# A change to a kernel

A Trainium2 kernel in raw Bass. Each change is traced through the code before it is run; then its result is given, and at the end why.

## The inputs

From the reference program:

~~~python
D_MODEL = 1024
BATCH = 1
SEQ = 512
DEPTH = 2
HEAD_DIM = 64
SWA_HEADS = 6
SWA_KV_HEADS = 2
SWA_GROUP = SWA_HEADS // SWA_KV_HEADS
WINDOW = 128
POOL_WINDOWS = (2, 4, 8, 16)
POOL_GROUP_DIM = 64
POOL_DIM = POOL_GROUP_DIM * len(POOL_WINDOWS)
MLA_HEADS = 6
Q_LORA = 256
KV_LORA = 128
QK_NOPE = 64
QK_ROPE = 32
V_HEAD = 64
QK_HEAD = QK_NOPE + QK_ROPE
ROPE_THETA = 10000.0
Q_BLOCK = 128
N_BUCKETS = 32
MAX_DISTANCE = 128
SWA_Q_DIM = SWA_HEADS * HEAD_DIM
SWA_KV_DIM = SWA_KV_HEADS * HEAD_DIM
MLA_OUT_DIM = MLA_HEADS * V_HEAD
IN_SPLITS = (SWA_Q_DIM, SWA_KV_DIM, SWA_KV_DIM, POOL_DIM, Q_LORA, KV_LORA, QK_ROPE)
IN_DIM = sum(IN_SPLITS)
MIX_DIM = SWA_Q_DIM + POOL_DIM + MLA_OUT_DIM
D_FF = -(-8 * D_MODEL // (3 * 256)) * 256
EPS = 1e-6
CHUNK = 64
MEM_LEN = 256
N_MIXERS = 2
N_A = (DEPTH + 1) // 2
N_B = DEPTH // 2
D_LRU = D_MODEL // 2
LRU_BLOCKS = 8
LRU_BLK = D_LRU // LRU_BLOCKS
CONV_WIDTH = 4
LRU_C = 8.0
FOX_HEADS = 8
FOX_HD = 64
XA_HEADS = 4
XA_HD = 128
def setup_inputs(seed=0):
    out = dict(first_inputs(seed))
    for name, value in second_inputs(seed + 1).items():
        if name != "x":
            out[name + "_2"] = value
    return out
def setup_inputs(seed=0):
    import zlib
    import numpy as np
    out = dict(_drawn_inputs(seed))
    spreads = {}
    factors = {'attn_norm': 3.745,
     'swa_q_gain': 8.0,
     'swa_k_gain': 8.0,
     'swa_sinks': 64.0,
     'pool_scale': 4.257,
     'mla_q_a_gain': 8.0,
     'mla_kv_a_gain': 8.0,
     'mla_q_nope_gain': 8.0,
     'mla_q_rope_gain': 8.0,
     'mla_k_nope_gain': 8.0,
     'mla_k_rope_gain': 8.0,
     'ffn_norm': 2.681,
     'norm_mix_2': 2.982,
     'norm_mem_2': 8.0,
     'xa_q_gain_2': 8.0,
     'xa_k_gain_2': 8.0,
     'b_rgate_2': 26.231,
     'b_igate_2': 27.16,
     'fox_q_gain_2': 22.379,
     'fox_k_gain_2': 24.426,
     'norm_mlp_2': 3.879,
     'conv_b_2': 3.029}
    for name, (base, spread) in spreads.items():
        noise = np.random.default_rng([zlib.crc32(name.encode()), seed]).standard_normal(out[name].shape)
        drawn = base * np.exp(spread * noise) if base else spread * noise
        out[name] = __import__('jax').numpy.asarray(drawn.astype(out[name].dtype))
    for name, factor in factors.items():
        out[name] = (out[name] * factor).astype(out[name].dtype)
    return out
~~~

## The kernel

This version passes the check below. Parts that the changes do not touch are left out, as marked.

~~~python
from contextlib import ExitStack
import numpy as np
import concourse.bass as bass
from concourse import mybir
F32 = mybir.dt.float32
F32R = mybir.dt.float32r
I32 = mybir.dt.int32
ALU = mybir.AluOpType
ACT = mybir.ActivationFunctionType
AX_X = mybir.AxisListType.X
P = 128
D = 1024
T = 512
KT = D // P
TB = T // P
M_MEM = 256
# ... lines 17 to 36 left out
def _columns():
# ... lines 38 to 44 left out
    for l in range(2):
# ... lines 46 to 57 left out
        take(f"mem{l}", 8)
# ... lines 59 to 85 left out
    def up(self, k=1):
        self.n += k
        return self.at()
# ... lines 89 to 91 left out
    def up(self):
        return self.count.at(self.u + 1)
# ... lines 94 to 110 left out
    before = [c.n for c in kept]
# ... lines 112 to 129 left out
class Mixer:
    def __init__(self, kind, name, heads, per_unit, rows, scale, tile0, group, kidx):
        self.kind, self.name, self.heads, self.per_unit = kind, name, heads, per_unit
        self.rows, self.scale, self.tile0, self.group, self.kidx = rows, scale, tile0, group, kidx
# ... lines 134 to 155 left out
    def tile(self, h):
        return self.tile0 + (h if self.name == "xa" else h // 2)
# ... lines 158 to 170 left out
SWA = Mixer("band", "swa", 6, 2, 64, 1.0, 0, 0, None)
# ... lines 172 to 174 left out
def build(nc, a):
    with ExitStack() as ctx:
# ... lines 177 to 186 left out
        x = view("x", X_AT, [KT, T])
        h = view("h", H_AT, [KT, 2, T], F32R)
# ... lines 189 to 223 left out
        def col(name, k=0):
            c = COLS[name] + k
            return vec[:, c:c + 1]
# ... lines 227 to 254 left out
        M_AT, O_AT = A_AT, A_AT + 32768
# ... lines 256 to 272 left out
        up = view("up", O_AT + 40960, [2, T])
# ... lines 274 to 276 left out
        memx = view("memx", M_AT, [KT, M_MEM])
        memh = view("memh", M_AT + 16384, [KT, 2, M_MEM], F32R)
# ... lines 279 to 327 left out
        h_hi_ready = sem("h_hi_ready")
# ... lines 329 to 350 left out
        def segments():
            for l, kind in enumerate(layers):
                j = l % 2
                if kind == "A":
# ... lines 355 to 357 left out
                    yield a["w_down_a"][j], 2 * KT, DOWN_A
                else:
                    yield (a["w_in_r"], N_IN_R, BLOCKS) if kind == "R" else (a["w_in_f"], N_IN_F, BLOCKS)
                    yield a["w_out_b"][j], N_OUT, BLOCKS
                    for half in range(2):
                        yield a["w_up"][j, half], HALF_B // 2, BLOCKS
                        yield a["w_down_b"][j, half], KT, BLOCKS
        block = ctx.enter_context(nc.Block())
        @block.sync
        def _(sp):
# ... lines 368 to 399 left out
            def side_loads(l, kind):
# ... lines 401 to 404 left out
                else:
                    sp.dma_start(memx[:, :, :], a["mem"].rearrange("(k p) t -> p k t", p=P)).then_inc(ld_mem, 16)
# ... lines 407 to 419 left out
            for l, kind in enumerate(layers):
# ... lines 421 to 431 left out
                if kind == "A":
                    bias_loads()
                    bk.close(USES_IN_A)
                    bk.close(SWA.uses())
# ... lines 436 to 464 left out
            for d in range(KT):
                sp.wait_ge(free[d % 2], bk.emptied(d % 2, d // 2))
                sp.dma_start(a["out"][d * P:(d + 1) * P, :], x[:, d, :]).then_inc(st_out, 16)
            sp.wait_ge(st_out, 16 * KT)
        @block.gpsimd
        def _(pool):
# ... lines 471 to 526 left out
            def tsc(out, in0, scale=1.0):
                pool.tensor_scalar(out, in0, scale, 1.0, ALU.mult, ALU.mult).then_inc(hi_done, 1)
                pool.wait_ge(hi_done, hi.up())
            def windows(l):
                pool.wait_ge(up_ready, l + 1)
                pool.wait_ge(ld_invc, 16 * (l + 1))
                def doubled(dst, src, rows, w):
                    tt(dst[rows, w:T], src[rows, w:T], src[rows, 0:T - w], ALU.add)
                    tsc(dst[rows, 0:w], src[rows, 0:w])
                every, high, low = slice(0, P), slice(64, P), slice(0, 64)
                for j in range(2):
# ... lines 538 to 548 left out
                    tsc(dpool[:, j, 0, :], t0)
                    tt(dpool[:, j, 1, :], t0, dpool[:, j, 0, :].bitcast(F32), ALU.subtract)
                    pool.sem_inc(pool_ready, 1)
            def mixed(rows, k, src=None):
# ... lines 553 to 555 left out
                tsc(act[rows, k, 0, :], src)
# ... lines 557 to 559 left out
            def prep(m, u):
                pool.wait_ge(hi_ready, qkh.up())
                s, sk = m.slot(u), m.kslot(u)
                q, n = m.qrows(), m.nkeys()
                tt(ql[s][q, :], t[q, 0, :], qh[s][q, :].bitcast(F32), ALU.subtract)
                for r, (k_hi, k_lo) in key_parts(m, u):
                    tt(k_lo[r, 0:n], t[r, 1, 0:n], k_hi[r, 0:n].bitcast(F32), ALU.subtract)
                pool.sem_inc(qk_ready, 1)
            def attention(m, nxt=None, chunk_at=None, recurrence=False, second_at=None, slot_done=None):
                prep(m, 1)
                for hd in range(m.heads + 2):
                    if m.starts(hd):
                        prep(m, m.starts(hd))
# ... lines 573 to 581 left out
                    if hd == m.heads and nxt:
                        prep(nxt, 0)
# ... lines 584 to 587 left out
            for l, kind in enumerate(layers):
# ... lines 589 to 591 left out
                if kind == "A":
                    bk.close(USES_IN_A)
                    prep(SWA, 0)
                    windows(l)
                    attention(SWA, MLA, 3)
                    attention(MLA, second_at=3, slot_done=7)
                elif kind == "R":
                    bk.close(USES_IN_R)
                    prep(XA, 0)
                    attention(XA, None, 2, True, second_at=4, slot_done=3)
                else:
                    bk.close(USES_IN_F)
                    prep(FOX, 0)
# ... lines 605 to 623 left out
        def _(pe):
# ... lines 625 to 649 left out
            def chunk():
                nonlocal g, fresh
                pe.wait_ge(w_ready, wr.up())
                g += 1
                fresh = True
                return (g - 1) % 2
            def tile(b, s, blk, n, v, wait=None, start=True, stop=True, off=0):
                for k in range(n):
                    if wait is not None:
                        pe.wait_ge(wait.sem, wait.up())
                    hi, lo = v(k + off, 0), v(k + off, 1)
                    last = passes(ps[b][:, 0:hi.shape[-1]], wh[s][:, blk + k, :], wl[s][:, blk + k, :],
                                  hi, lo, start and k == 0, stop and k == n - 1)
                return last
            def lead_pair(b0, b1, s):
                for j, b in enumerate((b0, b1)):
                    for k in range(KT - 1):
# ... lines 667 to 671 left out
                k = KT - 1
# ... lines 673 to 676 left out
            def token_major(b, s, src, tb, width, col=0):
# ... lines 678 to 680 left out
                for k in range(KT):
                    w_hi = wh[s][:, k * per:(k + 1) * per, :].rearrange("p b n -> p (b n)")
                    w_lo = wl[s][:, k * per:(k + 1) * per, :].rearrange("p b n -> p (b n)")
                    last = passes(ps[b][:, col:col + width], src[:, k, 0, cols], src[:, k, 1, cols],
                                  w_hi, w_lo, k == 0, k == KT - 1)
                return last
            def h_rows(k, half):
# ... lines 688 to 702 left out
            def done(last, tt):
                last.then_inc(ready[tt % 4], 1)
            def claim(tt):
                pe.wait_ge(free[tt % 4], bk.emptied(tt % 4, tt // 4 - 1))
                return tt % 4
            pe.wait_ge(consts_ready, 1)
            pe.wait_ge(ld_relb, 16)
            pe.wait_ge(ld_hot, 16)
            for half in range(2):
                pe.matmul(ps[4 + half][0:SWA_HEADS, 0:384], relb[0:32, 0:SWA_HEADS],
                          cst[0:32, C_HOT + 384 * half:C_HOT + 384 * (half + 1)],
                          start=True, stop=True).then_inc(ready[4 + half], 1)
            bk.close({4: 1, 5: 1})
            def in_a():
                lead_pair(claim(0), claim(1), chunk())
                norm_sums(True)
                for c in range(1, 4):
                    s = chunk()
                    for j in range(2):
                        tt = 2 * c + j
                        done(tile(claim(tt), s, 8 * j, KT, h_rows), tt)
                        if tt == 4:
                            pe.wait_ge(free[7], bk.emptied(7))
                            pe.wait_ge(sq_ready, sqr.up())
                            pe.matmul(ps[7][:, :], ones[:, :], sq[:, 0, :], start=True, stop=False).then_inc(sq_used, 1)
                            pe.wait_ge(sq_ready, sqr.up())
                            pe.matmul(ps[7][:, :], ones[:, :], sq[:, 1, :], start=False, stop=True).then_inc(ready[7], 1)
                            pe.wait_ge(free[6], bk.emptied(6))
                            pe.wait_ge(sq_ready, sqr.up())
                            pe.matmul(ps[6][:, :], ones[:, :], sq[:, 0, :], start=True, stop=True).then_inc(ready[6], 1)
                            pe.wait_ge(free[5], bk.emptied(5, -1))
                            gathered(3, 9, slice(64, 96), 5, 3, True, False)
                s = chunk()
                b0 = claim(8)
                for b in range(TB):
# ... lines 738 to 748 stand in the diff
                for b in range(TB):
                    cols = slice(b * P, (b + 1) * P)
                    bb = claim(11 + b)
                    done(passes(ps[bb][:, 0:384], ckvn[:, 0, cols], ckvn[:, 1, cols], w_hi, w_lo, True, True), 11 + b)
                for i in range(3):
                    bb = claim(15 + i)
                    done(passes(ps[bb][:, :], wh[s][:, 8 + i, :], wl[s][:, 8 + i, :], ckvn[:, 0, :], ckvn[:, 1, :],
# ... lines 756 to 765 stand in the diff
                    else:
                        gathered(1, i - 1, slice(0, 96), 5, 10 + i, False, False)
                gathered(1, 5, slice(0, 96), 5, 16, False, True)
                bk.close(late(USES_IN_A))
                return s
            def pooled(s, i):
                pe.wait_ge(pool_ready, poolr.up())
                pe.wait_ge(free[7], bk.emptied(7, i))
                passes(ps[7][:, :], wh[s][:, 12 + i, :], wl[s][:, 12 + i, :], dpool[:, i, 0, :],
                       dpool[:, i, 1, :], True, True).then_inc(ready[7], 1)
            def mem_in(t0, n0, gu, then=None):
                pe.wait_ge(mem_ready, mr.up(KT))
                pe.wait_ge(free[7], bk.emptied(7))
                pe.matmul(ps[7][:, 0:M_MEM], ones[:, :], ssq[:, 0:M_MEM], start=True, stop=True).then_inc(ready[7], 1)
                pe.wait_ge(free[6], bk.emptied(6))
                for b in range(2):
                    last = pe.matmul(ps[6][:, b:b + 1], ssq[:, b * P:(b + 1) * P], ones[:, 0:1],
                                     start=True, stop=True)
                last.then_inc(ready[6], 1)
                for c in range(2):
                    if c and then:
                        then()
                    s = chunk()
                    for j in range(2):
                        tt = t0 + 2 * c + j
                        done(tile(claim(tt), s, 8 * j, KT, lambda k, half: memh[:, k, half, :]), tt)
                pe.wait_ge(free[5], bk.emptied(5, gu - 1))
            def mem_values(t0):
                for c in range(2):
                    s = chunk()
                    for mb in range(2):
                        tt = t0 + 2 * c + mb
                        done(token_major(claim(tt), s, memh, mb, 256), tt)
# ... lines 799 to 801 left out
            def in_r():
                lead_pair(claim(0), claim(1), chunk())
                norm_sums(True)
                for c in range(1, 6):
                    s = chunk()
                    for j in range(2):
                        tt = 2 * c + j
                        done(tile(claim(tt), s, 8 * j, KT, h_rows), tt)
# ... lines 810 to 814 left out
                s = chunk()
                for j in range(4):
                    pe.wait_ge(uc_ready, ucr.up())
                    for gate in range(2):
                        tt = 16 + 2 * j + gate
                        bb = claim(tt)
                        done(passes(ps[bb][:, :], wh[s][:, 4 * gate + j, :], wl[s][:, 4 * gate + j, :],
# ... lines 822 to 826 left out
            def in_f():
                lead_pair(claim(0), claim(1), chunk())
                norm_sums(True)
                for tt in range(2, 9):
                    if tt % 2 == 0:
                        s = chunk()
                    done(tile(claim(tt), s, 8 * (tt % 2), KT, h_rows), tt)
# ... lines 834 to 839 left out
                for c in range(2):
                    s = chunk()
                    for b in range(TB):
                        tt = 9 + 4 * c + b
                        done(token_major(claim(tt), s, h, b, 256), tt)
# ... lines 845 to 847 left out
                for c in range(2):
                    s = chunk()
                    for j in range(2):
                        tt = 17 + 2 * c + j
                        done(tile(claim(tt), s, 8 * j, KT, h_rows), tt)
# ... lines 853 to 865 left out
            def prep(m, u):
                spread_to(6, u, u, m.group)
                if m.name == "swa":
                    if u == 0:
                        spread_to(7, 0, 3, m.group)
                elif m.name == "mla":
                    spread_to(7, 1 + u, 6 + u // 2, m.group)
                elif m.name == "fox":
                    spread_to(7, u, 4 + u, m.group)
                else:
                    spread_to(7, u, u, 64, M_MEM)
            def start(m):
                pe.wait_ge(rs_ready, rsr.up(2 if m.name == "xa" else 1))
                if m.name == "mla":
                    spread_to(7, 0, 9, m.group)
                prep(m, 0)
            def attention(m, vcols, keys, heads=None, nxt=None, s_pool=None):
# ... lines 883 to 981 left out
                prep(m, 1)
                score_rows(0, 0)
                score_rows(0, 1)
                for hd in range(m.heads + 1):
                    if hd + 1 < m.heads:
                        score_rows(hd + 1, 0)
                    if m.starts(hd):
                        prep(m, m.starts(hd))
# ... lines 990 to 1003 left out
            def out_proj(waits):
                def block(s, j, k):
                    return passes(ps[j][:, :], wh[s][:, 8 * j + k, :], wl[s][:, 8 * j + k, :],
                                  act[:, k, 0, :], act[:, k, 1, :], k == 0, k == KT - 1)
                for c in range(N_OUT):
                    s = chunk()
                    for j in range(2):
                        pe.wait_ge(free[j], bk.emptied(j, -1))
                        for k in range(KT - 1 if c == 0 else KT):
# ... lines 1013 to 1017 left out
                    if c == 0:
                        pe.wait_ge(mixed_ready, mixr.up(waits[KT - 1]))
                        for j in range(2):
                            block(s, j, KT - 1).then_inc(ready[j], 1)
# ... lines 1022 to 1024 left out
            def up_body(first):
                def body(i):
                    for s2 in range(2):
                        s = chunk()
# ... lines 1029 to 1034 left out
                        for j in range(2):
                            b = 2 * s2 + j
                            pe.wait_ge(free[b], bk.emptied(b, -1))
                            tile(b, s, 8 * j, KT, h_rows).then_inc(ready[b], 1)
                    bk.close({0: 1, 1: 1, 2: 1, 3: 1})
                return body
            def down_body(chunks, blocks):
                def body(i):
                    for b in range(2):
                        pe.wait_ge(free[b], bk.emptied(b, -1))
                        for c in range(chunks):
                            s = chunk()
# ... lines 1047 to 1051 left out
            for l, kind in enumerate(layers):
                if kind == "A":
                    s_pool = in_a()
                    bias_loaded[0] += 48
                    attention(SWA, lambda hd, j: vos[:, j, 64 * (hd % 2):64 * (hd % 2) + P], TB,
# ... lines 1057 to 1060 left out
                    repeat(pe, kept, KT // 2, down_body(2, DOWN_A), (ar,))
                else:
# ... lines 1063 to 1072 left out
                    for half in range(2):
                        repeat(pe, kept, HALF_B // 4, up_body(half == 0), (hr,))
                        repeat(pe, kept, KT // 2, down_body(1, HALF_B), (ar,))
                bk.close({7: 1})
        @block.scalar
        def _(sc):
# ... lines 1079 to 1090 left out
            def fn(out, in_, f, **kw):
                return sc.activation(out, in_, f, **kw)
            def exp_set():
                sc.preload_act_table_set("natural_log_exp_and_others")
            def stat(b, u, rows, n, scale):
# ... lines 1096 to 1099 left out
                fn(nt[rows, 0, 0:n], ps[b][rows, 0:n], ACT.Ln, scale=scale, bias=col("eps")[rows]).then_inc(act_step, 1)
                sc.wait_ge(act_step, step.up())
                fn(nt[rows, 1, 0:n], nt[rows, 0, 0:n], ACT.Exp, scale=-0.5).then_inc(stat_y, 1)
            def prep(m, u, after=None):
                sc.wait_ge(norm_qk, nqk.up())
                if after is not None:
                    sc.wait_ge(ready[3], bk.filled(3, (2 * after + 1) if m.kind == "causal" else after))
                q, n = m.qrows(), m.nkeys()
                last = fn(qh[m.slot(u)][q, :], t[q, 0, :], ACT.Copy)
                for r, (k_hi, k_lo) in key_parts(m, u):
                    last = fn(k_hi[r, 0:n], t[r, 1, 0:n], ACT.Copy)
                last.then_inc(hi_ready, 1)
            def square_rows(k, b, gains):
                sc.wait_ge(free[b], bk.emptied(b))
                sc.wait_ge(h_ready, hr.at(-1))
                fn(h[:, k, 0, :], x[:, k, :], ACT.Copy, scale=col(gains, k)).then_inc(h_hi_ready, 1)
                fn(sq[:, b, :], x[:, k, :], ACT.Square).then_inc(square_ready, 1)
# ... lines 1117 to 1119 left out
            for dst, c0 in ((ident, C_IDENT), (ones, C_ONES), (ident_r, C_IDENT), (anti_r, C_ANTI), (neg_ones_r, C_ONES),
                            (maskt_r, C_MASKT), (maskq_r, C_MASKQ)):
                fn(dst[:, :], cst[:, c0:c0 + P], ACT.Copy, scale=-1.0 if dst is neg_ones_r else 1.0)
            fn(gather[:, :, :].rearrange("p a n -> p (a n)"), cst[:, C_GATHER:C_GATHER + 256], ACT.Copy)
            last = fn(spread[:, :, :].rearrange("p a n -> p (a n)"), cst[:, C_SPREAD:C_SPREAD + N_SPREAD * P], ACT.Copy)
            last.then_inc(consts_ready, 1)
            sc.wait_ge(ld_x, 16)
            for k in range(KT):
                if k >= 2:
                    sc.wait_ge(h_ready, hr.at(-1))
                fn(h[:, k, 0, :], x[:, k, :], ACT.Copy, scale=col("attn0", k)).then_inc(h_hi_ready, 1)
                fn(sq[:, k % 2, :], x[:, k, :], ACT.Square).then_inc(square_ready, 1)
                hr.n += 1
            sc.wait_ge(turns_ready, 1)
            fn(rev[:, :], ang[:, :], ACT.Sin).then_inc(sines_ready, 1)
            exp_set()
            bk.close({4: 1, 5: 1})
            def squares(order):
# ... lines 1138 to 1149 left out
                    mk = marks[n - 2]
                    if isinstance(mk, int):
                        sc.wait_ge(sq_used, base + mk)
                    else:
                        sc.wait_ge(ready[mk[0]], bk.filled(*mk))
                def square(n, rows, src, width=T):
                    wait_for(n)
                    fn(sq[rows, n % 2, 0:width], src, ACT.Square).then_inc(sq_ready, 1)
                return square
            full = slice(0, P)
            def in_a():
                square = squares(["u", (7, 1), (6, 1), "u", "u", "u", "u", (4, 0)] + ["u"] * 8 + [(5, 0)])
                stat(7, 0, full, T, 1.0 / D)
                stat(6, 0, full, TB, 1.0 / D)
                for n, (src, b, u) in enumerate([(cq[:, 0, :], 0, 0), (cq[:, 1, :], 1, 0), (ckv[:, :], 2, 0)]):
                    sc.wait_ge(free[b], bk.emptied(b, u))
                    square(n, full, src)
                sc.wait_ge(free[3], bk.emptied(3))
                square(3, slice(64, 96), krr[64:96, :])
                stat(7, 1, full, T, 1.0 / 256)
                stat(6, 1, full, T, 1.0 / 128)
                for i in range(4):
                    sc.wait_ge(free[i], bk.emptied(i, 1))
                    square(4 + i, full, swq[:, i, :] if i < 3 else swk[:, :])
                stat(4, 0, slice(0, 32), T, 1.0)
                for b in range(TB):
                    tt = 11 + b
                    sc.wait_ge(ready[tt % 4], bk.filled(tt % 4, tt // 4))
                    fn(vom[:, b, :].rearrange("p (h a c) -> p h a c", h=3, a=3)[:, :, 0::2, :],
                       ps[tt % 4][:, 0:384].rearrange("p (h a c) -> p h a c", h=3, a=2),
                       ACT.Copy).then_inc(free[tt % 4], 1)
                for i in range(3):
                    tt = 15 + i
                    sc.wait_ge(ready[tt % 4], bk.filled(tt % 4, tt // 4))
                    square(8 + i, full, ps[tt % 4][:, :])
                    fn(kraw[:, i, :], ps[tt % 4][:, :], ACT.Copy).then_inc(free[tt % 4], 1)
                prep(SWA, 0)
                for i in range(MLA_HEADS):
                    tt = 18 + i
                    sc.wait_ge(ready[tt % 4], bk.filled(tt % 4, tt // 4))
# ... lines 1190 to 1208 stand in the diff
                    square(i, full, rxq[:, i, :])
                stat(7, 1, full, M_MEM, 1.0 / D)
                stat(6, 1, full, 2, 1.0 / D)
                stat(4, 0, slice(0, 32), T, 1.0)
                for i in range(4):
                    sc.wait_ge(free[i], bk.emptied(i, 3))
                    square(4 + i, full, rxk[:, i, :], M_MEM)
                stat(5, 0, slice(0, 32), M_MEM, 1.0)
                for i in range(4):
                    fn(rg[:, i, :], rg[:, i, :], ACT.Gelu_apprx_tanh).then_inc(gelu_ready, 1)
                for j in range(4):
                    for gate, bias, dst in ((1, "ib", ru), (0, "rb", ra)):
                        tt = 16 + 2 * j + gate
                        sc.wait_ge(ready[tt % 4], bk.filled(tt % 4, tt // 4))
                        fn(dst[:, j, :], ps[tt % 4][:, :], ACT.Sigmoid, bias=col(bias, j)).then_inc(free[tt % 4], 1)
                sc.wait_ge(free[2], bk.emptied(2, 5))
                for j in range(4):
                    fn(rth[:, j, :], ra[:, j, :], ACT.Tanh, scale=csp[:, j:j + 1]).then_inc(act_step, 1)
                    step.up()
                sc.wait_ge(act_step, step.at())
                for j in range(4):
                    fn(ra[:, j, :], ra[:, j, :], ACT.Exp, scale=csn[:, j:j + 1]).then_inc(act_step, 1)
                    step.up()
                sc.wait_ge(act_step, step.at())
                prep(XA, 0)
                for j in range(4):
                    fn(rth[:, j, :], rth[:, j, :], ACT.Sqrt).then_inc(sqrt_ready, 1)
                exp_set()
                bk.close(USES_IN_R)
            def in_f():
                square = squares(["u"] * 7 + [(4, 0)] + ["u"] * 3 + [(4, 1)] + ["u"] * 3 + [(5, 1)])
                stat(7, 0, full, T, 1.0 / D)
                stat(6, 0, full, TB, 1.0 / D)
                sc.wait_ge(fz_ready, 1)
                fn(fa[0:16, :], fz[0:16, :], ACT.Abs).then_inc(act_step, 1)
                sc.wait_ge(act_step, step.up())
# ... lines 1245 to 1251 stand in the diff
                    sc.wait_ge(free[tt % 4], bk.emptied(tt % 4, tt // 4))
                    square(i, full, fq[:, i, :] if i < 4 else fk[:, i - 4, :])
                stat(4, 0, slice(0, 32), T, 1.0)
                for i in range(4):
                    tt = 17 + i
                    sc.wait_ge(free[tt % 4], bk.emptied(tt % 4, tt // 4))
                    square(8 + i, full, fxq[:, i, :])
                stat(4, 1, slice(0, 32), T, 1.0)
                stat(7, 1, full, M_MEM, 1.0 / D)
                stat(6, 1, full, 2, 1.0 / D)
                prep(FOX, 0)
                for i in range(4):
                    tt = 21 + i
                    sc.wait_ge(free[tt % 4], bk.emptied(tt % 4, tt // 4))
                    square(12 + i, full, fxk[:, i, :], M_MEM)
                stat(5, 1, slice(0, 32), M_MEM, 1.0)
                bk.close(USES_IN_F)
            def attention(m, l, nxt=None):
                def exponentials(hd):
                    pt = pts[m.name][hd % 2]
                    if m.kind == "causal":
                        for j in range(TB):
                            b, n = 2 + j % 2, T - j * P
                            sc.wait_ge(ready[b], bk.filled(b, 2 * hd + j // 2))
                            bias = nck[:, j, 2 * hd:2 * hd + 1] if m.name == "fox" else 0.0
                            ins = fn(pt[:, j * T:j * T + n], ps[b][:, 0:n], ACT.Exp, scale=m.scale, bias=bias)
                            ins.then_inc(free[b], 1)
                    else:
                        for j in range(2):
                            n = 384 if m.kind == "band" and j == 1 else T
                            sc.wait_ge(ready[2 + j], bk.filled(2 + j, hd))
                            ins = fn(pt[:, j * T:j * T + n], ps[2 + j][:, 0:n], ACT.Exp, scale=m.scale)
                            ins.then_inc(free[2 + j], 1)
                    if m.name == "swa":
# ... lines 1286 to 1288 left out
                        fn(es[s, :], ps[5][s, :], ACT.Exp, bias=col(f"sink{l}", sink)[s]).then_inc(free[5], 1)
                def reciprocal(hd):
# ... lines 1291 to 1298 left out
                    fn(rt[v, :], src, ACT.Ln).then_inc(act_step, 1)
                    sc.wait_ge(act_step, step.up())
                    fn(rt[v, :], rt[v, :], ACT.Exp, scale=-1.0).then_inc(recip_ready, 1)
                def diagonals(hd, half):
# ... lines 1303 to 1309 left out
                    for i in (0, 1) if half == 0 else (2, 3):
                        ins = fn(dgs[m.name][hd % 2][:, i, :], ident[:, :], ACT.Copy, scale=mx[hd % 2][:, i:i + 1])
# ... lines 1312 to 1314 left out
                prep(m, 1)
                diagonals(0, 1)
                for hd in range(m.heads + 2):
# ... lines 1318 to 1323 left out
                    if m.starts(hd):
                        prep(m, m.starts(hd), hd)
                    if hd == m.heads and nxt:
                        prep(nxt, 0)
# ... lines 1328 to 1330 left out
            def rounded(k, src):
                sc.wait_ge(prod_ready, prod.up())
                dst = act[:, k, 0, :] if isinstance(k, int) else act[:, bass.ds(k, 1), 0, :].rearrange("p a t -> p (a t)")
                fn(dst, src, ACT.Copy).then_inc(act_hi_ready, 1)
            def silu_body(i):
                for s in range(2):
                    sc.wait_ge(free[2 * s], bk.emptied(2 * s))
                    fn(t[:, 2 + s, :], t[:, s, :], ACT.Silu).then_inc(silu_ready, 1)
# ... lines 1339 to 1344 left out
            def row_squares(gains):
                for k in range(KT):
# ... lines 1347 to 1349 left out
            for l, kind in enumerate(layers):
                if kind == "A":
                    in_a()
                    attention(SWA, l, MLA)
                    attention(MLA, l)
                    if l == 0:
                        sc.wait_ge(lam_in, 1)
                        fn(sm[:, 20:24], sm[:, 16:20], ACT.Exp, scale=-1.0).then_inc(lam_out, 1)
# ... lines 1358 to 1382 left out
        def _(dve):
# ... lines 1384 to 1396 left out
            hhi = Count(h_hi_ready, kept)
# ... lines 1398 to 1411 left out
            def tsc(out, in0, s1, s2=None, op0=ALU.mult, op1=ALU.bypass, sig=chain):
                dve.tensor_scalar(out, in0, s1, s2, op0, op1).then_inc(sig.sem, 1)
                dve.wait_ge(sig.sem, sig.up())
# ... lines 1415 to 1417 left out
            def split(src, hi, lo, sig):
                tsc(hi, src, 1.0)
                tt(lo, src, hi.bitcast(F32), ALU.subtract, sig)
            def stat(b, u, rows, n, scale, out, last=sdone):
# ... lines 1422 to 1424 left out
                tsc(v, ps[b][rows, 0:n], scale, EPS, ALU.mult, ALU.add, bk.empties(b, u))
# ... lines 1426 to 1428 left out
            def head_stat(b, u, n, group):
                stat(b, u, slice(0, 32), n, 1.0, t[0:32, 3, 0:n])
                rows = slice(group, group + 32)
                tsc(rsh[rows, 0:n], t[0:32, 3, 0:n], 1.0)
                tsc(t[rows, 2, 0:n], t[0:32, 3, 0:n], 1.0)
                tt(rsl[rows, 0:n], t[rows, 2, 0:n], rsh[rows, 0:n].bitcast(F32), ALU.subtract, rsr)
# ... lines 1435 to 1440 left out
            def normed_rows(k, gains):
                dve.wait_ge(square_ready, sqd.up())
                tt(ssq[:, :], ssq[:, :], sq[:, k % 2, :], ALU.add)
                dve.wait_ge(h_hi_ready, hhi.up())
                stt(h[:, k, 1, :], x[:, k, :], col(gains, k), h[:, k, 0, :].bitcast(F32), ALU.mult, ALU.subtract, hr)
# ... lines 1446 to 1451 left out
            for k in range(KT):
                normed_rows(k, "attn0")
            dve.wait_ge(ld_pos, 16)
            tsc(t[:, 0, :], posi[:, :], 1.0)
            tsc(t[:, 1, :], t[:, 0, :], col("freq"))
            tsc(t[:, 2, :], t[:, 1, :], float(1 / (2 * np.pi)), col("turn"), ALU.mult, ALU.add)
            tsc(t[:, 2, :], t[:, 2, :], 12582912.0, None, ALU.add)
            tsc(t[:, 2, :], t[:, 2, :], 12582912.0, None, ALU.subtract)
# ... lines 1460 to 1464 left out
            tsc(t[:, 1, :], t[:, 1, :], col("phase"), None, ALU.add)
# ... lines 1466 to 1468 left out
            tsc(cs[:, :], rev[:, :], col("sign"))
            for name in ("swaq0", "swaq1", "foxq"):
                tsc(col(name), col(name), HEAD_SCALE)
# ... lines 1472 to 1479 left out
            tsc(exh[six, :], ext[six, :], 1.0)
# ... lines 1481 to 1483 left out
            def decay_rates():
                lam = vec[:, COLS["lam"]:COLS["lam"] + 4]
                tsc(sm[:, 24:28], lam, -1.0)
                dve.tensor_tensor(sm[:, 16:20], sm[:, 24:28], lam, ALU.max).then_inc(lam_in, 1)
                dve.wait_ge(lam_out, 1)
                tsc(sm[:, 28:32], sm[:, 20:24], 2.0, None, ALU.add)
# ... lines 1490 to 1493 left out
                tsc(csp, sm[:, 28:32], 1.0 / 19, 1.0 / 17, ALU.mult, ALU.add)
                for odd in (15, 13, 11, 9, 7, 5, 3, 1):
                    tt(csp, csp, sm[:, 28:32], ALU.mult)
                    tsc(csp, csp, 1.0 / odd, None, ALU.add)
                tt(csp, csp, sm[:, 20:24], ALU.mult)
                tsc(sm[:, 24:28], sm[:, 24:28], 0.0, 4.0, ALU.max, ALU.mult)
                stt(csp, csp, 8.0, sm[:, 24:28], ALU.mult, ALU.add)
                tsc(csn, csp, -2.0)
            def evac(b, u, dst, rows=full, width=T):
                dve.wait_ge(ready[b], bk.filled(b, u))
                tt(dst, ps[b][rows, 0:width], rstd[rows, 0:width], ALU.mult, bk.empties(b, u))
            def in_a(l):
                tsc(cgk[:, :], cs[:, :], col(f"mlakr{l}"))
                stat(7, 0, full, T, 1.0 / D, rstd[:, :])
                stat(6, 0, full, TB, 1.0 / D, rtok)
                evac(0, 0, cq[:, 0, :])
                evac(1, 0, cq[:, 1, :])
                evac(2, 0, ckv[:, :])
                evac(3, 0, krr[64:P, :], slice(64, P))
                tt(krp[64:96, :], krr[64:96, :], cgk[64:96, :], ALU.mult)
                tt(t[64:96, 0, :], krr[96:P, :], cgk[96:P, :], ALU.mult)
                tt(krp[64:96, :], krp[64:96, :], t[64:96, 0, :], ALU.add)
                dve.wait_ge(sq_ready, sqr.n + 4)
                tsc(cgq[:, :], cs[:, :], col(f"mlaq{l}"))
                dve.memset(vom[:, :, :].rearrange("p b n -> p (b n)"), 1.0).then_inc(dve_step, 1)
                dve.wait_ge(dve_step, chain.up())
                dve.memset(vos[:, :, :].rearrange("p b n -> p (b n)"), 1.0).then_inc(dve_step, 1)
                dve.wait_ge(dve_step, chain.up())
                evac(0, 1, swq[:, 0, :])
                stat(7, 1, full, T, 1.0 / 256, t[:, 1, :])
                for k in range(2):
                    stt(t[:, 0, :], cq[:, k, :], col(f"cq{l}", k), t[:, 1, :], ALU.mult, ALU.mult)
                    split(t[:, 0, :], cqn[:, k, 0, :], cqn[:, k, 1, :], chain if k == 0 else lat)
                stat(6, 1, full, T, 1.0 / 128, t[:, 1, :])
                stt(t[:, 0, :], ckv[:, :], col(f"ckv{l}"), t[:, 1, :], ALU.mult, ALU.mult)
                split(t[:, 0, :], ckvn[:, 0, :], ckvn[:, 1, :], lat)
                evac(1, 1, swq[:, 1, :])
                evac(2, 1, swq[:, 2, :])
                evac(3, 1, swk[:, :])
                dve.wait_ge(ready[0], bk.filled(0, 2))
                for b in range(TB):
                    tsc(vos[:, b, :].rearrange("p (a c) -> p a c", a=3)[:, 0::2, :],
# ... lines 1536 to 1544 stand in the diff
                if l == 0:
                    dve.wait_ge(st_ext, 32)
                for i in range(MLA_HEADS):
                    b, u = (18 + i) % 4, (18 + i) // 4
                    dve.wait_ge(ready[b], bk.filled(b, u))
                    dve.wait_ge(sq_ready, s0 + 12 + i)
                    tt(qc[0:96, i, :], ps[b][0:96, :], cgq[0:96, :], ALU.mult)
                    tt(ts[64:96, :], ps[b][96:P, :], cgq[96:P, :], ALU.mult, bk.empties(b, u))
                    tt(qc[64:96, i, :], qc[64:96, i, :], ts[64:96, :], ALU.add)
                sqr.n += 17
                bk.close(late(USES_IN_A))
            def mixed_out():
                if mixo.n >= 2:
                    dve.wait_ge(mixed_ready, mixs.at(-1))
                mixs.n += 1
                return sq[:, mixo.n % 2, :]
            def pooled(l, j):
                dve.wait_ge(ready[7], bk.filled(7, 1 + j))
                tsc(up[:, j, :], ps[7][:, :], col(f"pools{l}", j), sig=bk.empties(7, 1 + j))
            def mem_row(j, k):
# ... lines 1565 to 1571 stand in the diff
                stat(7, 1, full, M_MEM, 1.0 / D, scale[:, 0:M_MEM])
                stat(6, 1, full, 2, 1.0 / D, rtokm)
            def mem_keys(t0, xk, scale):
                for i in range(4):
                    b, u = (t0 + i) % 4, (t0 + i) // 4
                    dve.wait_ge(ready[b], bk.filled(b, u))
                    tt(xk[:, i, :], ps[b][:, 0:M_MEM], scale[:, 0:M_MEM], ALU.mult, bk.empties(b, u))
            def mem_values(t0, xv, i):
                b, u = (t0 + i) % 4, (t0 + i) // 4
                dve.wait_ge(ready[b], bk.filled(b, u))
                c, mb = i // 2, i % 2
                tsc(xv[:, mb, c * 256:(c + 1) * 256], ps[b][:, 0:256], rtokm[:, mb:mb + 1], sig=bk.empties(b, u))
            def in_r(j):
                stat(7, 0, full, T, 1.0 / D, rstd[:, :])
                stat(6, 0, full, TB, 1.0 / D, rtok)
                dve.memset(ssq[:, 0:M_MEM], 0.0).then_inc(dve_step, 1)
                dve.wait_ge(dve_step, chain.up())
                for i in range(12):
                    dst = (ru, rg, rxq)[i // 4]
# ... lines 1591 to 1598 stand in the diff
                head_stat(5, 0, M_MEM, 64)
                bk.close(EARLY_IN)
                start(XA, 2)
                for i in range(4):
                    mem_values(24, rxv, i)
                bk.close(late(USES_IN_R))
            def recurrence(i):
                dve.wait_ge(sqrt_ready, sqrtr.up())
                w, hs = nt[:, 0, :], nt[:, 1, :]
                stt(w, ra[:, i, :], 1.0, rth[:, i, :], ALU.add, ALU.mult)
                tt(w, w, ru[:, i, :], ALU.mult)
                tt(w, w, uc[:, i, :], ALU.mult)
                dve.tensor_tensor_scan(hs, ra[:, i, :], w, 0.0, ALU.mult, ALU.add).then_inc(dve_step, 1)
                dve.wait_ge(dve_step, chain.up())
                dve.wait_ge(gelu_ready, gel.up())
                dst = mixed_out()
                tt(dst, hs, rg[:, i, :], ALU.mult, mixo)
            def conv(i):
                tsc(uc[:, i, :], ru[:, i, :], col("convw", 12 + i), col("convb", i), ALU.mult, ALU.add)
                for back in (1, 2, 3):
                    w = col("convw", 4 * (3 - back) + i)
                    stt(uc[:, i, back:T], ru[:, i, 0:T - back], w, uc[:, i, back:T], ALU.mult, ALU.add)
                split(uc[:, i, :], uch[:, i, 0, :], uch[:, i, 1, :], ucr)
            def in_f(j):
                dve.memset(vof[:, :, :].rearrange("p b n -> p (b n)"), 1.0).then_inc(dve_step, 1)
                dve.wait_ge(dve_step, chain.up())
                stat(7, 0, full, T, 1.0 / D, rstd[:, :])
                stat(6, 0, full, TB, 1.0 / D, rtok)
                r = slice(0, 16)
                evac(0, 0, fz[r, :], r)
                dve.tensor_scalar(fz[r, :], fz[r, :], col("bf")[r], None, ALU.add).then_inc(fz_ready, 1)
                dve.wait_ge(fz_ready, 1)
                dve.wait_ge(fl_ready, 1)
# ... lines 1632 to 1637 left out
                tsc(fch[r, :], fa[r, :], -1.0)
# ... lines 1639 to 1646 left out
                tsc(nck[:, :, :].rearrange("p b n -> p (b n)"), ps[5][:, 0:64], 1.0, sig=bk.empties(5, 0))
                for c in range(2):
                    for b in range(TB):
# ... lines 1650 to 1653 left out
                        tsc(dst, src, rtok[:, b:b + 1], sig=bk.empties(n % 4, n // 4))
                head_stat(4, 0, T, 0)
# ... lines 1656 to 1658 left out
                tsc(rsh[32:64, :], t[0:32, 3, :], 1.0)
                tsc(t[32:64, 2, :], t[0:32, 3, :], 1.0)
# ... lines 1661 to 1667 left out
                head_stat(5, 1, M_MEM, 64)
                bk.close(late(USES_IN_F))
            tq, tk = t[:, 0, :], t[:, 1, :]
            def prep(m, l, u):
                dve.wait_ge(ready[6], bk.filled(6, u))
                if nqk.n:
                    dve.wait_ge(qk_ready, nqk.at())
                rows = slice(0, 96) if m.name == "mla" else full
                if m.name == "mla":
                    tt(tq[rows, :], qc[rows, u, :], ps[6][rows, :], ALU.mult, bk.empties(6, u))
                else:
                    src, g = {"swa": (swq, f"swaq{l}"), "fox": (fq, "foxq"),
                              "xa": (rxq if layers[l] == "R" else fxq, f"xaq{l - 2}")}[m.name]
                    stt(tq, src[:, u, :], col(g), ps[6][:, :], ALU.mult, ALU.mult, bk.empties(6, u))
                if m.name == "swa":
                    if u == 0:
                        dve.wait_ge(ready[7], bk.filled(7))
                        stt(tk, swk[:, :], col(f"swak{l}"), ps[7][:, :], ALU.mult, ALU.mult, bk.empties(7, 0))
                elif m.name == "mla":
                    dve.wait_ge(ready[7], bk.filled(7, 1 + u))
                    r = slice(64 * (u % 2), 64 * (u % 2) + 64)
                    stt(tk[0:64, :], kraw[r, u // 2, :], col(f"mlak{l}")[r], ps[7][r, :], ALU.mult, ALU.mult,
                        bk.empties(7, 1 + u))
                elif m.name == "fox":
                    dve.wait_ge(ready[7], bk.filled(7, u))
                    if u == 1:
                        halves(key_tiles["fox"][1])
                    stt(tk, fk[:, u, :], col("foxk"), ps[7][:, :], ALU.mult, ALU.mult, bk.empties(7, u))
                else:
                    dve.wait_ge(ready[7], bk.filled(7, u))
                    xk, n = rxk if layers[l] == "R" else fxk, M_MEM
                    stt(tk[:, 0:n], xk[:, u, :], col(f"xak{l - 2}"), ps[7][:, 0:n], ALU.mult, ALU.mult,
                        bk.empties(7, u))
                dve.sem_inc(norm_qk, 1)
                nqk.up()
# ... lines 1703 to 1710 left out
            def start(m, l):
                if m.name in ("swa", "fox"):
                    halves(key_tiles[m.name][0])
                if m.name == "mla":
                    dve.wait_ge(ready[7], bk.filled(7, 0))
                    for s in range(2):
                        zero(kh[s], slice(96, P))
                        zero(kl[s], slice(96, P))
                    r = slice(64, 96)
                    tt(ts[r, :], krp[r, :], ps[7][r, :], ALU.mult, bk.empties(7, 0))
                    for s in range(2):
                        split(ts[r, :], kh[s][r, :], kl[s][r, :], chain)
                prep(m, l, 0)
            def attention(m, l, nxt=None):
                def maxima(hd, half):
# ... lines 1726 to 1741 left out
                    if m.name == "swa":
                        dve.wait_ge(free[b], bk.emptied(b, hd))
                        two_mx = mxs[:, 2 * half:2 * half + 2]
                        dve.tensor_scalar(two_mx, two_mx, col(f"sink{l}", 3 * (hd % 2) + hd // 2), None,
# ... lines 1746 to 1760 left out
                prep(m, l, 1)
                maxima(0, 1)
                if m.name == "swa":
                    head_stat(5, -1, T, 32)
                for hd in range(m.heads + 2):
                    if hd + 1 < m.heads:
                        maxima(hd + 1, 0)
                    if m.starts(hd):
                        prep(m, l, m.starts(hd))
# ... lines 1770 to 1784 left out
            def resid(gains):
# ... lines 1786 to 1788 left out
                for k in range(KT):
# ... lines 1790 to 1818 left out
            for l, kind in enumerate(layers):
                if kind == "A":
                    in_a(l)
                    attention(SWA, l, MLA)
# ... lines 1823 to 1898 left out
def vectors(v):
# ... lines 1900 to 1912 left out
    for l in range(2):
# ... lines 1914 to 1926 left out
        put(f"mem{l}", v["norm_mem_2"][l])
# ... lines 1928 to 1955 left out
def kernel(**inputs):
# ... lines 1957 to 1965 left out
    gate, up = v["w_gate"], v["w_up"]
# ... lines 1967 to 1970 left out
    arrays = {
# ... lines 1972 to 1978 left out
        "mem": v["mem_2"][0].T,
# ... lines 1980 to 2005 left out
~~~

## The check

Each version is built for the chip and then run in the instruction-level simulator with its race detector on. The run must end, and the outputs must be finite and agree with the reference within bounds. A version can fail by a data race, a semaphore race, a deadlock, NaN or inf, wrong values, a read of memory that it has not written, or a refusal by the build. The simulator fills memory that was never written with NaN and refuses most reads of bytes that still belong to an earlier tile.

## Change 1, to the kernel above

~~~diff
--- before.py
+++ after.py
@@ -738,11 +738,11 @@
                     last = token_major(b0, s, h, b, P, col=b * P)
                 done(last, 8)
                 done(tile(claim(9), s, 8, KT, h_rows), 9)
+                s = chunk()
+                done(tile(claim(10), s, 0, KT, h_rows), 10)
                 pe.wait_ge(free[4], bk.emptied(4, -1))
                 for i in range(4):
                     gathered(0, i, slice(0, P), 4, 4 + i, i == 0, i == 3)
-                s = chunk()
-                done(tile(claim(10), s, 0, KT, h_rows), 10)
                 pe.wait_ge(lat_ready, lat.up(2))
                 w_hi = wh[s][:, 11:14, :].rearrange("p b n -> p (b n)")
                 w_lo = wl[s][:, 11:14, :].rearrange("p b n -> p (b n)")
@@ -756,10 +756,11 @@
                                 True, True), 15 + i)
                     if i:
                         gathered(0, 5 + i, slice(0, P), 5, 7 + i, False, False)
+                s = chunk()
                 bk.close(EARLY_IN)
-                start(SWA)
-                s = chunk()
                 for i in range(MLA_HEADS):
+                    if i == 2:
+                        start(SWA)
                     done(tile(claim(18 + i), s, 2 * i, 2, lambda k, half: cqn[:, k, half, :]), 18 + i)
                     if i == 0:
                         gathered(0, 8, slice(0, P), 5, 10, False, False)
@@ -1190,19 +1191,20 @@
                     square(11 + i, slice(0, 96), ps[tt % 4][0:96, :])
                 stat(5, 0, slice(0, 32), T, 1.0)
                 bk.close(USES_IN_A)
-            def mem_squares():
+            def mem_squares(j):
                 sc.wait_ge(ld_mem, 16 * mem_loads[0])
                 for k in range(KT):
                     if k >= 2:
                         sc.wait_ge(mem_ready, mr.at(-1))
                     fn(sq[:, k % 2, 0:M_MEM], memx[:, k, :], ACT.Square).then_inc(square_ready, 1)
+                    fn(memh[:, k, 0, :], memx[:, k, :], ACT.Copy, scale=col(f"mem{j}", k)).then_inc(h_hi_ready, 1)
                     mr.n += 1
             mem_loads = [0]
             def in_r():
                 square = squares(["u", "u", "u", (4, 0), "u", "u", "u", (5, 0)])
                 stat(7, 0, full, T, 1.0 / D)
                 stat(6, 0, full, TB, 1.0 / D)
-                mem_squares()
+                mem_squares(0)
                 sc.wait_ge(mem_ready, mr.at())
                 for i in range(4):
                     sc.wait_ge(free[i], bk.emptied(i, 2))
@@ -1245,7 +1247,7 @@
                 fn(fe[0:16, :], fa[0:16, :], ACT.Exp, scale=-1.0).then_inc(act_step, 1)
                 sc.wait_ge(act_step, step.up())
                 fn(fa[0:16, :], fe[0:16, :], ACT.Ln, bias=col("one")[0:16]).then_inc(fl_ready, 1)
-                mem_squares()
+                mem_squares(1)
                 sc.wait_ge(mem_ready, mr.at())
                 for i in range(8):
                     tt = 1 + i
@@ -1536,9 +1538,9 @@
                         ps[0][:, b * P:(b + 1) * P].rearrange("p (a c) -> p a c", a=2), rtok[:, b:b + 1],
                         sig=chain if b < TB - 1 else bk.empties(0, 2))
                 evac(1, 2, up[:, 0, :])
-                head_stat(4, 0, T, 0)
                 evac(2, 2, up[:, 1, :])
                 dve.sem_inc(up_ready, 1)
+                head_stat(4, 0, T, 0)
                 bk.close(EARLY_IN)
                 start(SWA, l)
                 s0 = sqr.n
@@ -1565,7 +1567,7 @@
                 c = f"mem{j}"
                 dve.wait_ge(square_ready, sqd.up())
                 tt(ssq[:, 0:M_MEM], ssq[:, 0:M_MEM], sq[:, k % 2, 0:M_MEM], ALU.add)
-                tsc(memh[:, k, 0, :], memx[:, k, :], col(c, k))
+                dve.wait_ge(h_hi_ready, hhi.up())
                 stt(memh[:, k, 1, :], memx[:, k, :], col(c, k), memh[:, k, 0, :].bitcast(F32),
                     ALU.mult, ALU.subtract, mr)
             def mem_out(scale):
@@ -1591,8 +1593,8 @@
                     evac(i % 4, i // 4, dst[:, i % 4, :])
                     if i < KT:
                         mem_row(j, i)
-                    if 4 <= i < 8:
-                        conv(i - 4)
+                    if i >= 5 and i % 2:
+                        conv((i - 5) // 2)
                 mem_out(t[:, 1, :])
                 head_stat(4, 0, T, 32)
                 mem_keys(12, rxk, t[:, 1, :])
~~~

### Trace

1. The diff in order.
   - PE `in_a`: `chunk()` and tile 10 (bank 2) move ahead of the four `gathered(0, i, ..., 4, 4 + i, ...)` into bank 4.
   - PE `in_a` tail: the last `chunk()` moves above `bk.close(EARLY_IN)`. `start(SWA)` (banks 6 and 7, `rs_ready`) moves from before the `MLA_HEADS` loop to its trip `i == 2`.
   - ScalarE `mem_squares(j)`: gains a copy into `memh[:, k, 0, :]` with an increment of `h_hi_ready`. Both callers pass an index, 0 or 1.
   - VectorE `in_a`: `head_stat(4, 0, T, 0)` moves below `evac(2, 2, up[:, 1, :])` and `sem_inc(up_ready)`.
   - VectorE `mem_row`: the `tsc` into `memh` hi becomes a wait on `h_hi_ready`.
   - VectorE `in_r`: `conv` runs at i = 5, 7, 9, 11 in place of 4 to 7.

2. Tile 10 moved up. `claim(10)` waits `bk.emptied(2, 1)`, the emptying of tile 6. VectorE gives that in `evac(2, 1, swq[:, 2, :])`, which stands before `evac(3, 1, ...)` and before anything about bank 4. Could the later bank 4 sums block it? It needs tile 6, and stands behind `stat(6, 1)` in VectorE's stream, and neither needs gathers 4 to 7. On ScalarE, squares 4 to 7 wait for `emptied(i, 1)` and for marks (6, 1), "u", "u", "u". The marks "u" for squares 6 and 7 belong to gathers 4 and 5. PE reaches those after tile 10, and tile 10 needs no square beyond 3. No cycle here.

3. `head_stat(4, 0)` moved down. VectorE now waits tile 9 (`evac(1, 2)`) and tile 10 (`evac(2, 2)`), then bank 4. PE issues tiles 8, 9, 10, then gathers 4 to 7, so the new orders match. Tile 13 (bank 1) waits the evacuation of tile 9, and tile 14 (bank 2) that of tile 10. Both are free of tiles 11 and 12. `rs_ready` still comes before VectorE's `start(SWA, l)`.

4. The last chunk in `in_a`. The chunk order stays the same: tile 10, the `ckvn` products and the `kraw` products use one chunk, then the `2 * i` blocks use the next. `s` is rebound only after the `wh[s][:, 8 + i, :]` products. The release of weight slots through `fresh` is in omitted lines. The returned `s` for `pooled` is the same chunk as before.

5. `start(SWA)` at `i == 2`: what now runs ahead of it on PE?
   - Trip 0: `claim(18)` is bank 2, `emptied(2, 3)`, tile 14 emptied by ScalarE's `vom` copy. Then comes `gathered(0, 8, ..., 5, 10)`, square 10. ScalarE makes square 10 as `square(8 + i)` with i = 2, before its `prep(SWA, 0)`. Trip 0 completes.
   - Trip 1: `claim(19)` is bank 3, `emptied(3, 3)`, tile 15, emptied by the `kraw` copy. Then the `else` branch runs `gathered(1, 0, slice(0, 96), 5, 11)`, which consumes square 11.
   - Trip 2 would then issue `start(SWA)`.

6. Who makes square 11? ScalarE: `square(11 + i, slice(0, 96), ps[tt % 4][0:96, :])` with i = 0, tt = 18. That loop stands after `prep(SWA, 0)` in the same stream. That `prep` begins `sc.wait_ge(norm_qk, nqk.up())`. The printed increment of `norm_qk` is `dve.sem_inc(norm_qk, 1)` at the end of VectorE's `prep`. In layer 0 this is the first one, so the count is 0 until VectorE finishes `prep(SWA, l, 0)`.

7. Can VectorE finish it? `start(SWA, l)` calls `prep(m, l, 0)`, whose first line is `dve.wait_ge(ready[6], bk.filled(6, u))`, u = 0 after `bk.close(EARLY_IN)`. The fill is PE's `spread_to(6, u, u, m.group)`, in `prep(m, 0)`, called by `start(SWA)`. It also waits `ready[7]` from `spread_to(7, 0, 3, ...)`, in the same call. Earlier fills of bank 6 are counted in EARLY_IN, so they do not meet the new value.

8. Does `gathered` really wait for square 11? Its body is in the omitted lines. Evidence from printed ones: squares 0, 1, 2 take `sqr.up()` each, and `gathered` carries the numbers 3, 4 to 7, 8, 9, 10, 11 and so on to 16. That matches ScalarE's squares 0 to 16 and VectorE's `sqr.n += 17`. The only PE reads of squares 3 to 16 are through `gathered`, so the wait must be there for the starting kernel to be free of a race. Trip 1 therefore waits for `sq_ready` at base + 12. VectorE's `s0 + 12 + i` uses the same value for tile 18. By then only squares 0 to 10 exist, 11 increments.

9. The cycle is then: PE, trip 1, waits for square 11. ScalarE waits `norm_qk` before square 11. VectorE waits `ready[6]` before `norm_qk`. PE's fill of bank 6 is queued behind trip 1. PE matmuls start in program order, and the Trainium skill's PSUM page calls the ScalarE and VectorE queues strict FIFO, so no engine can step over its wait. GpSimd's `prep(SWA, 0)` waits `hi_ready`, which ScalarE cannot give either. In the old order `start(SWA)` came before trip 0, so `ready[6]` did not depend on square 11.

10. The memory hunks, briefly. ScalarE writes `memh` hi per k and increments `h_hi_ready`. VectorE waits once per row, 8 and 8, then subtracts. The operands are SBUF with a [P, 1] scale from `col`. `mem_in` on PE waits `mr.up(KT)`, raised by the `stt` after that wait. Whether the earlier contents of the `memh` region are finished for ScalarE depends on omitted lines. `conv` at 5, 7, 9, 11 gives indices 0 to 3, all after `ru` is filled at i = 0 to 3. All of this belongs to later layers.

11. Weighing. The cycle sits in an A layer's `in_a`, on every schedule, and the first A layer meets it before any memory code. An earlier race is not seen in the printed lines. The remaining doubt is the omitted body of `gathered`: without its wait this would be a race. Expected: the run stops with PE, ScalarE and VectorE waiting on each other.

Verdict before the run: it deadlocks (chance of passing: 3 in 100).

### Result

The version deadlocked.

~~~text
DeadlockException: Deadlock detected!
simulate(): machine quiescent with 16 timeline(s) still parked — deadlock:
  Core 0: ACT waits for DVE, DVE waits for PE, PE waits for ACT.
  The program has branches, so an instruction said to be still to come may never run.
  Core 0: ACT is stuck at I-10869 (Activation, kernel.py:1093): norm_qk (Sem156) is 0 and must be >= 1. DVE I-12856 (EventSemaphore, just before kernel.py:1412) would add 1, but comes 3 instructions after I-12851, where DVE is stuck; 29 more instructions would add to it.
  Core 0: DVE is stuck at I-1
~~~

## Trying a fix

Steps 6 to 9 found this cycle: ACT's `norm_qk` (Sem156) is 0, needs 1, and DVE's adding I-12856 stands behind stuck I-12851; the message is cut there. `start(SWA)` must precede trip 1's gather of square 11; `i == 1` supplies that and keeps trip 0 ahead.

~~~diff
--- before.py
+++ after.py
@@ -760,5 +760,5 @@
                 bk.close(EARLY_IN)
                 for i in range(MLA_HEADS):
-                    if i == 2:
+                    if i == 1:
                         start(SWA)
                     done(tile(claim(18 + i), s, 2 * i, 2, lambda k, half: cqn[:, k, half, :]), 18 + i)
~~~

Trip 0 needs only tile 14's bank emptied and square 10, both given by ScalarE before `prep(SWA, 0)`. The fills of banks 6 and 7 then precede square 11's gather, so `norm_qk` can rise. No count changes, since `bk.close(EARLY_IN)` still precedes both. The remaining risk lies in what the deadlock hid: the aliasing of `memh` under ScalarE's new writes and the later `conv` calls, which partly rest on left-out lines. Passing is the likelier outcome. Chance of passing: 86 in 100.

The patched version passed the check.

The run confirms that the ring is gone and that the deadlock hid no second fault that this check finds; the patched version was not run on a chip. This is a cure. It gives up one trip of the delay: tile 19 now follows `start(SWA)`. The cause's "must precede trip 1's gather" is too strong: ScalarE's `prep(SWA, 0)` could stand after square 11 instead. No run tested the `memh` or `conv` hunks alone.

## Why change 1 failed

The rule comes from the code: a wait must not stand ahead of the work that its own signal depends on. Before the change, `start(SWA)` preceded trip 0, so raising `norm_qk` needed none of the squares that ScalarE makes after `prep(SWA, 0)`. A chip would hang too, since the PSUM page gives in-order matmuls and strict FIFO for ScalarE and VectorE (not run).

The trace in hindsight. The forecast was right, and by the real cause. Step 6 decided it; steps 5 and 7 supplied the other two links. Recounting gives the same values: square 11 is the twelfth, tile 18 is in bank 2, tile 19 in bank 3. Step 8 inferred the wait in `gathered` from its numbering, the body being left out; "PE waits for ACT" bears it out. Step 7's remark on earlier bank 6 fills rested on unseen counts. Step 10 left the earlier use of the `memh` region open; the deadlock came first and does not settle it, but the patched version keeps those hunks and passed the check.

To carry over. When a block that feeds another engine is moved later in one queue, list what the work now ahead of it waits for, and check that the engine producing those inputs is not already parked on a signal that depends on the moved block.
